# A change to a kernel

A Trainium2 kernel in Tile for eight cores. Each change is traced through the code before it is run; then its result is given, and at the end why.

## The inputs

From the reference program:

~~~python
D_MODEL = 1024
BATCH = 1
SEQ = 512
DEPTH = 2
GRID_W = 64
CTX_LEN = 256
EPS = 1e-6
CONV_DIM = 512
CONV_WIDTH = 31
MLSTM_HEADS = 4
MLSTM_QK = 64
MLSTM_V = 128
MLSTM_CHUNK = 64
AB_SIZES = (CONV_DIM, CONV_DIM, MLSTM_HEADS * MLSTM_QK, MLSTM_HEADS * MLSTM_QK,
            MLSTM_HEADS * MLSTM_V, MLSTM_HEADS * MLSTM_V, 4 * MLSTM_HEADS)
AB_IN = sum(AB_SIZES)
AB_OUT = CONV_DIM + MLSTM_HEADS * MLSTM_V
MLA_HEADS = 16
MLA_Q_LORA = 512
MLA_KV_LORA = 256
MLA_NOPE = 64
MLA_ROPE = 32
MLA_V = 64
MLA_QK = MLA_NOPE + MLA_ROPE
MLA_IN = MLA_Q_LORA + MLA_KV_LORA + MLA_ROPE
ROPE_BASE = 10000.0
ATTN_BLOCK = 128
FFN_DIM = 2816
FFN_CONV_WIDTH = 3
kernel_name = 'hybrid_conformer_mlstm_mla_prefix_dit'
~~~

The reference program's inputs, by name, type and shape, before any split over the cores:

~~~text
x: bfloat16 [1, 512, 1024]
c: bfloat16 [1, 1024]
ctx: bfloat16 [1, 256, 1024]
c_ctx: bfloat16 [1024]
ada_w: bfloat16 [2, 1024, 6144]
ada_b: bfloat16 [2, 6144]
ab_w_in: bfloat16 [1, 1024, 2576]
ab_gate_bias: bfloat16 [1, 16]
ab_conv_w: bfloat16 [1, 31, 512]
ab_conv_b: bfloat16 [1, 512]
ab_ln_g: bfloat16 [1, 512]
ab_ln_b: bfloat16 [1, 512]
ab_head_gain: bfloat16 [1, 512]
ab_w_out: bfloat16 [1, 1024, 1024]
mla_w_in: bfloat16 [1, 1024, 800]
mla_q_norm: bfloat16 [1, 512]
mla_kv_norm: bfloat16 [1, 256]
mla_w_uq: bfloat16 [1, 512, 1536]
mla_w_ukv: bfloat16 [1, 256, 2048]
mla_q_gain: bfloat16 [1, 96]
mla_k_gain: bfloat16 [1, 96]
mla_w_out: bfloat16 [1, 1024, 1024]
ffn_w_in: bfloat16 [2, 1024, 5632]
ffn_conv_w: bfloat16 [2, 3, 2816]
ffn_conv_b: bfloat16 [2, 2816]
ffn_w_out: bfloat16 [2, 2816, 1024]
~~~

## The kernel

This version passes the check below. Parts that the changes do not touch are left out, as marked.

~~~python
from contextlib import ExitStack
import numpy as np
import ml_dtypes
import concourse.bass as bass
from concourse import mybir
from concourse.kernels.custom_comms import mesh
BF = mybir.dt.bfloat16
F32 = mybir.dt.float32
F16 = mybir.dt.float16
ACT = mybir.ActivationFunctionType
ALU = mybir.AluOpType
AX = mybir.AxisListType
GROUPS = [list(range(8))]
EPS = 1e-6
NEG = -1.0e30
# ... lines 16 to 26 left out
def _tables():
# ... lines 28 to 33 left out
    inb = np.zeros((2, 128, 128), np.float32)
    big = np.zeros((2, 128, 4, 512), np.float32)
# ... lines 36 to 38 left out
        inb[d] = np.where((p[:, None] - p[None, :]) * s >= 0, 0.0, NEG)
# ... lines 40 to 48 left out
    pneg = np.where(p01 > 0, 0.0, NEG).astype(np.float32)
# ... lines 50 to 53 left out
    ], axis=2).astype(np.float32)
# ... lines 55 to 62 left out
    C = np.repeat(c.T, 2, axis=0).astype(np.float32)
    S = np.repeat(s.T, 2, axis=0).astype(np.float32)
# ... lines 65 to 71 left out
    R = np.zeros((96, 96), np.float32)
# ... lines 73 to 81 left out
def kernel(tc, ins, outs):
    nc = tc.nc
    tab = {k: nc.inline_tensor(v, name="tab" + k) for k, v in _tables().items()}
    pid = nc.sync.partition_id()
    head = pid // 2
    dirn = pid % 2
# ... lines 88 to 90 left out
    with tc.sbuf_pool(name="w", bufs=1) as wp, tc.sbuf_pool(name="wk", bufs=1) as wk, \
            tc.sbuf_pool(name="rot", bufs=2) as rot, ExitStack() as scope, tc.psum_pool(name="ps", bufs=4) as pp:
        def ps2(name="pp"):
            return pp.tile([128, 2, 512], F32, name=name, tag="pp")
        ld = nc.sync.dma_start
        lda = nc.scalar.dma_start
        s1 = scope.enter_context(tc.sbuf_pool(name="s1", bufs=1))
        def gate(dmas, after):
            tc.add_manual_dep(dmas.ins, after.ins.name, mybir.DependencyInfo(
                mybir.DependencyClass.Sync, mybir.DependencyReason.DATA), reason="load order")
        def collective(out, in_, stream=None, **kind):
            reducing = "reduce" in kind
            with tc.collective(replica_groups=GROUPS, shared_outs=[out], shared_ins=[in_] if reducing else [], sems=1, stream=stream) as cc:
                (recv,) = cc.sems
                inc = cc.remote_dma_broadcast_einops(out, in_, remote_sem=recv, **kind)
                trig = cc.last_trigger
                cc.wait_inc(recv, inc, acquire=[out], acquire_for_writing=[in_] if reducing else [])
            return trig
        xo = s1.tile([96, 1024], BF, name="xo")
        ld(out=xo[32:96, :], in_=ins["x"][0][bass.ds(pid * 64, 64), :])
        ld(out=xo[0:32, :], in_=ins["ctx"][0][bass.ds(pid * 32, 32), :])
        crow = wp.tile([16, 128], BF, name="crow")
        lda(out=crow[0:8, :], in_=ins["c"][0].rearrange("(k p) -> k p", p=128))
        lda(out=crow[8:16, :], in_=ins["c_ctx"][:].rearrange("(k p) -> k p", p=128))
        identb = wp.tile([128, 128], BF, name="identb")
        lda(out=identb[:], in_=tab["identb"][:, :])
        identh = wp.tile([128, 128], F16, name="identh")
        nc.vector.tensor_copy(identh[:], identb[:])
        ada01 = wp.tile([128, 8, 2, 128], BF, name="ada01")
        for ch in range(2):
            ld(out=ada01[:, :, ch, :], in_=ins["ada_w"][0].rearrange("(k p) n -> p k n", p=128)[:, :, bass.ds(pid * 128 + 1024 * ch, 128)])
        adab01 = wp.tile([1, 2, 128], BF, name="adab01")
        ld(out=adab01[:], in_=ins["ada_b"][0:1, :].rearrange("o (c n) -> o c n", n=1024)[:, 0:2, bass.ds(pid * 128, 128)])
        xc = s1.tile([96, 8, 128], BF, name="xc")
        ld(out=xc[32:96], in_=ins["x"][0].rearrange("(r t) n -> t r n", t=64)[:, :, bass.ds(pid * 128, 128)])
        ld(out=xc[0:32], in_=ins["ctx"][0].rearrange("(r t) n -> t r n", t=32)[:, :, bass.ds(pid * 128, 128)])
        wab = wp.tile([128, 8, 450], BF, name="wab")
        abw = ins["ab_w_in"][0].rearrange("(k p) n -> p k n", p=128)
        for dst, src, n in ((448, dirn * 8 + head + 2560, 1), (449, dirn * 8 + head + 2564, 1), (320, head * 128 + 1536, 128),
                            (192, head * 64 + 1024, 64), (256, head * 64 + 1280, 64),
                            (0, pid * 64 + 512, 64), (64, pid * 64 + 2048, 64), (128, pid * 64, 64)):
            ld(out=wab[:, :, dst:dst + n], in_=abw[:, :, bass.ds(src, n)])
        vrow = s1.tile([64, 128], BF, name="vrow")
# ... lines 134 to 163 stand in the diff
            ds = []
            for g in range(2):
                ds.append(ld(out=wi[:, :, g, :], in_=ins["ffn_w_in"][L].rearrange("(k p) n -> p k n", p=128)[:, :, bass.ds(pid * 352 + 2816 * g, 352)]))
            ds.append(ld(out=wo[:, 0:2, :], in_=ins["ffn_w_out"][L][0:256, :].rearrange("(k p) n -> p k n", p=128)))
            ds.append(ld(out=wo[0:96, 2, :], in_=ins["ffn_w_out"][L][256:352, :]))
# ... lines 169 to 181 stand in the diff
            ds.append(ld(out=ada0[:], in_=ins["ada_w"][0].rearrange("(k p) n -> p k n", p=128)[:, :, bass.ds(pid * 512 + 2048, 512)]))
            ada1 = wp.tile([128, 8, 768], BF, name="ada1", tag="t12")
            ds.append(ld(out=ada1[:], in_=ins["ada_w"][1].rearrange("(k p) n -> p k n", p=128)[:, :, bass.ds(pid * 768, 768)]))
            adab = wp.tile([1, 1280], BF, name="adab")
            ds.append(ld(out=adab[:, 0:512], in_=ins["ada_b"][0:1, bass.ds(pid * 512 + 2048, 512)]))
            ds.append(ld(out=adab[:, 512:1280], in_=ins["ada_b"][1:2, bass.ds(pid * 768, 768)]))
            abwo = wp.tile([128, 8, 1024], BF, name="abwo", tag="wo")
            ds.append(ld(out=abwo[:], in_=ins["ab_w_out"][0].rearrange("(k p) n -> p k n", p=128)))
# ... lines 190 to 199 stand in the diff
            wukv = wp.tile([128, 2, 256], BF, name="wukv")
            ds.append(ld(out=wukv[:], in_=ins["mla_w_ukv"][0].rearrange("(k p) n -> p k n", p=128)))
            ropeq = wp.tile([96, 2, 512], F16, name="ropeq")
            ds.append(ld(out=ropeq[64:96, :, :], in_=tab["ropeq"][:, :, :]))
            ropek = wp.tile([96, 2, 96], F32, name="ropek")
            ds.append(ld(out=ropek[64:96, :, :], in_=tab["ropek"][bass.ds(pid, 1), :, :, :].rearrange("o p a b -> (o p) a b")))
            rT = wp.tile([96, 96], BF, name="rT")
            ds.append(ld(out=rT[:], in_=tab["rT"][:, :]))
            rT2 = wp.tile([64, 64], BF, name="rT2")
            ds.append(ld(out=rT2[:], in_=tab["rT2"][:, :]))
            for d in ds:
# ... lines 211 to 222 stand in the diff
        nc.vector.memset(ones16[:], 16.0)
        onesf = wp.tile([128, 128], F32, name="onesf")
        nc.vector.memset(onesf[:], 1.0)
        epst = wp.tile([128, 1], F32, name="epst")
        nc.vector.memset(epst[:], EPS)
        lnsc = wp.tile([128, 1], F32, name="lnsc")
        nc.vector.memset(lnsc[:], float(-0.5 * np.log(96.0)))
        nc.scalar.preload_act_table_set("natural_log_exp_and_others")
        act = nc.scalar.activation
        V = nc.vector
# ... lines 233 to 238 stand in the diff
        rstd(rso_[:], rso_[:], 1024, rows=96)
        rsa = s1.tile([96, 8], F32, name="rsa")
        collective(rsa[:].rearrange("p (r o) -> p r o", o=1), rso_[:], repeat="R p f -> S p R f", stream="mods")
        cs = s1.tile([16, 128], F32, name="cs")
        act(cs[:], crow[:], ACT.Exp, scale=-1.0)
        V.tensor_scalar(cs[:], cs[:], 1.0, None, op0=ALU.add)
        V.reciprocal(cs[:], cs[:])
        csb = s1.tile([16, 128], F16, name="csb")
        V.tensor_tensor(csb[:], cs[:], crow[:], op=ALU.mult)
        pt = pp.tile([128, 1024], F16, name="ptc", tag="pp")
        nc.tensor.transpose(pt[:, 0:16], csb[:], identh[0:16, 0:16])
        scT = wp.tile([128, 2, 8], F16, name="scT")
        V.tensor_copy(scT[:].rearrange("p a b -> p (a b)"), pt[:, 0:16])
        pm = ps2()
        for ch in range(2):
            for k in range(8):
                nc.tensor.matmul(pm[:, 0, 2 * ch:2 * ch + 2], lhsT=ada01[:, k, ch, :], rhs=scT[:, :, k], start=k == 0, stop=False)
            nc.tensor.matmul(pm[:, 0, 2 * ch:2 * ch + 2], lhsT=adab01[:, ch, :], rhs=onesb[0:1, 0:2], start=False, stop=True)
        mod0 = wp.tile([128, 2, 2], F32, name="mod0")
        V.tensor_copy(mod0[:, 0, :], pm[:, 0, 0:2])
        V.tensor_scalar(mod0[:, 1, :], pm[:, 0, 2:4], 1.0, None, op0=ALU.add)
        xn = s1.tile([96, 8, 128], F16, name="xn")
        for r in range(8):
            if r % 2 == 0:
                act(xn[:, r, :], xc[:, r, :], ACT.Copy, scale=rsa[:, r:r + 1])
            else:
                V.tensor_scalar(xn[:, r, :], xc[:, r, :], rsa[:, r:r + 1], None, op0=ALU.mult)
        ptx = pp.tile([128, 8, 96], F16, name="ptx", tag="pp")
        for r in range(8):
            nc.tensor.transpose(ptx[:, r, :], xn[:, r, :], identh[0:96, 0:96])
# ... lines 269 to 279 stand in the diff
        vt = wp.tile([128, 64], F32, name="vt")
        V.tensor_copy(vt[:], ptv[:, 0:64])
        ptw = pp.tile([128, 1024], BF, name="ptw", tag="pp")
        nc.tensor.transpose(ptw[:, 0:31], cwrow[:].rearrange("k s c -> k (s c)"), identb[0:31, 0:31])
# ... lines 284 to 293 left out
        for pz in range(2):
            nc.gpsimd.tensor_tensor(cw[:, :, pz, :], dm[:].unsqueeze(1).to_broadcast([128, 16, 64]),
                                    wT[:, :, pz].unsqueeze(2).to_broadcast([128, 16, 64]), op=ALU.mult)
# ... lines 297 to 299 left out
        xT = wp.tile([128, 8, 96], F32, name="xT")
        V.tensor_copy(xT[:], pto[:])
        def mod(L, c, s, w, f0=0, nf=8):
            return mods[:, L, 8 * c + f0:8 * c + f0 + nf, s].unsqueeze(2).to_broadcast([128, nf, w])
        def proj(c0, n):
            p = ps2()
            for k in range(8):
                nc.tensor.matmul(p[0:n, 0, :], lhsT=wab[:, k, c0:c0 + n], rhs=hT0[:, k, 256:768], start=k == 0, stop=k == 7)
# ... lines 308 to 313 stand in the diff
        gb = s1.tile([128, 2], F32, name="gb")
        V.tensor_copy(gb[:], gbias[:])
        for half in range(2):
            p = ps2()
            for j in range(3):
                b = 3 * half + j
                o = p[:, 0, 130 * j:130 * j + 130]
                for k in range(8):
                    nc.tensor.matmul(o, lhsT=hT0[:, k, 128 * b:128 * b + 128], rhs=wab[:, k, 320:450], start=k == 0, stop=k == 7)
            v3 = p[:, 0, 0:390].rearrange("p (j n) -> p j n", n=130)
            V.tensor_tensor(gt[:, 3 * half:3 * half + 3, :], v3[:, :, 128:130], gb[:].unsqueeze(1).to_broadcast([128, 3, 2]), op=ALU.add)
            nc.scalar.copy(vt1[:, 3 * half:3 * half + 3, 0:128], v3[:, :, 0:128])
# ... lines 326 to 328 left out
        act(tmp6[:], tmp6[:], ACT.Exp, scale=-1.0)
        act(tmp6[:], tmp6[:], ACT.Ln, bias=1.0)
        V.scalar_tensor_tensor(lf[:], gt[:, :, 1], 0.0, tmp6[:], op0=ALU.min, op1=ALU.subtract)
        x36 = s1.tile([128, 6, 6], F32, name="x36")
        X6 = s1.tile([128, 6], F32, name="X6")
        V.tensor_tensor(x36[:], lf[:].unsqueeze(1).to_broadcast([128, 6, 6]), p01.rearrange("p (a b) -> p a b", a=6), op=ALU.mult)
        V.tensor_reduce(X6[:], x36[:], axis=AX.X, op=ALU.add)
        pB = ps2()
        nc.tensor.matmul(pB[:, 0, 0:6], lhsT=tri, rhs=lf[:], start=True, stop=False)
        nc.tensor.matmul(pB[:, 0, 0:6], lhsT=onesf[:], rhs=X6[:], start=False, stop=True)
        Bc = s1.tile([128, 6], F32, name="Bc")
        V.tensor_copy(Bc[:], pB[:, 0, 0:6])
        aj = s1.tile([128, 6], F32, name="aj")
        V.tensor_tensor(aj[:], gt[:, :, 0], Bc[:], op=ALU.subtract)
        def bcast_rows(col):
            p = ps2()
            for b in range(6):
                o = p[:, 0, 128 * (b - 2):128 * (b - 1)] if b >= 2 else p[:, 1, 128 * b:128 * b + 128]
                nc.tensor.transpose(o, col[:, b:b + 1].to_broadcast([128, 128]), identf[:])
            return p
        qT = s1.tile([64, 768], F16, name="qT")
        kT = s1.tile([64, 768], F16, name="kT")
        p = proj(192, 128)
# ... lines 352 to 357 stand in the diff
        act(sg[:, 256:768], pgo[0:64, 0, :], ACT.Sigmoid)
        act(sg[:, 0:256], pgo[0:64, 1, 0:256], ACT.Sigmoid)
        act(P[64:128, :, 1, 32:96], pgo[64:128, 0, :].rearrange("p (r t) -> p r t", t=64), ACT.Sigmoid)
        last_sig = act(P[64:128, :, 1, 0:32], pgo[64:128, 1, 0:256].rearrange("p (r t) -> p r t", t=32), ACT.Sigmoid)
        ld6 = nc.scalar.preload_act_table_set("natural_log_exp_and_others")
        nosync(ld6, last_sig, "table order")
        ul = s1.tile([128, 544], F16, name="ul")
# ... lines 365 to 387 stand in the diff
        nc.gpsimd.tensor_copy(ul[64:128, 14:526], ul[0:64, 15:527])
# ... lines 389 to 405 stand in the diff
        for j in range(16):
# ... lines 407 to 431 stand in the diff
            V.tensor_tensor(PT[:, jb, 0:512], p[:, 0, :], E[:, jb, 0:512], op=ALU.mult)
            if jb < 2:
                nc.tensor.matmul(p[:, 1, 0:256], lhsT=kT[:, 128 * jb:128 * jb + 128], rhs=qT[:, 0:256], start=True, stop=True)
                V.tensor_tensor(PT[:, jb, 512:768], p[:, 1, 0:256], E[:, jb, 512:768], op=ALU.mult)
        hd = s1.tile([128, 6, 128], F16, name="hd")
        den = s1.tile([128, 6], F32, name="den")
        for half in range(2):
            p = ps2()
            for jj in range(3):
# ... lines 441 to 443 left out
                for jb in range(nj):
                    c0 = 512 + 128 * b if b < 2 else 128 * (b - 2)
                    nc.tensor.matmul(o, lhsT=PT[:, jb, c0:c0 + 128], rhs=vt1[:, jb, :], start=jb == 0, stop=jb == nj - 1)
            v3 = p[:, 0, 0:387].rearrange("p (j n) -> p j n", n=129)
            dh = den[:, 3 * half:3 * half + 3]
            V.scalar_tensor_tensor(dh, v3[:, :, 128], -1.0, em[:, 3 * half:3 * half + 3], op0=ALU.mult, op1=ALU.max)
            V.tensor_tensor(dh, v3[:, :, 128], dh, op=ALU.max)
            V.reciprocal(dh, dh)
            V.tensor_tensor(hd[:, 3 * half:3 * half + 3, :], v3[:, :, 0:128], dh.unsqueeze(2).to_broadcast([128, 3, 128]), op=ALU.mult)
        pth = pp.tile([128, 768], F16, name="pth", tag="pp")
        for b in range(6):
            nc.tensor.transpose(pth[:, 128 * b:128 * b + 128], hd[:, b, :], identh[:])
# ... lines 456 to 464 stand in the diff
        V.tensor_copy(uT[64:128], Q[0:64, 1:8:2, 1, :])
        V.tensor_copy(so[0:64], Q[64:128, 0:8:2, 1, :])
        V.tensor_copy(so[64:128], Q[64:128, 1:8:2, 1, :])
        hs = s1.tile([128, 4, 96], F32, name="hs", tag="kT")
        V.tensor_tensor(hs[:], Q[:, 0:8:2, 0, :], Q[:, 1:8:2, 0, :], op=ALU.add)
# ... lines 470 to 473 left out
        pl = ps2()
        for m in range(4):
            nc.tensor.matmul(pl[:, 0, 0:96], lhsT=onesb[:], rhs=uT[:, m, :], start=m == 0, stop=m == 3)
        for m in range(4):
            nc.tensor.matmul(pl[:, 0, 96:192], lhsT=onesb[:], rhs=usq[:, m, :], start=m == 0, stop=m == 3)
        nc.tensor.matmul(pl[:, 1, 0:384], lhsT=onesb[:], rhs=hsq[:].rearrange("p a b -> p (a b)"), start=True, stop=True)
        mu = s1.tile([128, 96], F32, name="mu")
        var = s1.tile([128, 96], F32, name="var")
        V.tensor_scalar(mu[:], pl[:, 0, 0:96], 1.0 / 512, None, op0=ALU.mult)
        V.tensor_tensor(var[:], mu[:], mu[:], op=ALU.mult)
        V.scalar_tensor_tensor(var[:], pl[:, 0, 96:192], 1.0 / 512, var[:], op0=ALU.mult, op1=ALU.subtract)
# ... lines 485 to 496 left out
        act(sl[:], sl[:], ACT.Exp, scale=-1.0)
        act(sl[:], sl[:], ACT.Ln, bias=1.0)
        act(sl[:], sl[:], ACT.Exp, scale=-1.0)
        V.tensor_tensor(mix[:, 0:4, :], un[:], sl[:], op=ALU.mult)
        V.tensor_tensor(hs[:], hs[:], hr[:], op=ALU.mult)
        for m in range(4):
            V.scalar_tensor_tensor(mix[:, 4 + m, :], hs[:, m, :], vt[:, 8 + m:9 + m], so[:, m, :], op0=ALU.mult, op1=ALU.mult)
        def out_proj(w, rhs_list, WT):
            p = ps2()
            for f in range(8):
                o = p[:, f // 4, (f % 4) * WT:(f % 4) * WT + WT]
# ... lines 508 to 510 left out
        def segs(WT):
            return ((1, 0, 32), (0, 32, 64)) if WT == 96 else ((0, 0, 64),)
        def resid_psum(xin, p, L, c, WT, xoff):
            t = wk.tile([128, 8, 96], F32, name="rtmp", tag="rtmp")
            for bank in range(2):
                y = p[:, bank, 0:4 * WT].rearrange("p (f t) -> p f t", t=WT)
# ... lines 517 to 527 stand in the diff
            p = ps2()
            for f in range(8):
                nc.tensor.matmul(p[:, 0, 0:WT], lhsT=onesb[:], rhs=sq[:, f, 0:WT], start=f == 0, stop=f == 7)
            rr = wk.tile([128, 96], F32, name="rr", tag="rr")
            rstd(rr[:, 0:WT], p[:, 0, 0:WT], 1024)
            t = wk.tile([128, 8, 96], F32, name="rtmp", tag="rtmp")
            V.tensor_tensor(t[:, :, 0:WT], xin, rr[:, 0:WT].unsqueeze(1).to_broadcast([128, 8, WT]), op=ALU.mult)
            for s, o, w in segs(WT):
                V.tensor_tensor(t[:, :, o:o + w], t[:, :, o:o + w], mod(L, c + 1, s, w), op=ALU.mult)
                V.tensor_tensor(out[:, :, o:o + w], t[:, :, o:o + w], mod(L, c, s, w), op=ALU.add)
        y = out_proj(abwo, [mix[:, k, :] for k in range(8)], 96)
        resid_psum(xT[:], y, 0, 2, 96, 0)
        def ffn(L, xin, WT):
            hm = wk.tile([128, 8, 96], F16, name=f"hm{L}")
            modnorm(xin, L, 3, WT, hm)
            hT = wk.tile([128, 8, 8, WT], F16, name=f"hT{L + 1}", tag="A")
# ... lines 544 to 550 stand in the diff
            msz = (128, 128, 96)
            last = None
            for mt in range(3):
                n = msz[mt]
                cg = [vt[0:n, o0 + (2 * i + mt if mt < 2 else 6 + i):o0 + (2 * i + mt if mt < 2 else 6 + i) + 1] for i in range(3)]
                cb = vt[0:n, o0 + 9 + mt:o0 + 10 + mt]
                pg, pv = ps2(), ps2()
                for bank, ntok, w, o in sg_:
                    for g, p in ((0, pg), (1, pv)):
                        for k in range(8):
                            nc.tensor.matmul(p[0:n, bank, 0:ntok], lhsT=fwi[L][:, k, g, 128 * mt:128 * mt + n], rhs=hT[:, :, k, o:o + w], start=k == 0, stop=k == 7)
                for bank, ntok, w, o in sg_:
                    t = rot.tile([128, 512], F32, name="cv")
                    g = pg[0:n, bank, 0:ntok]
                    act(t[0:n, 0:ntok], g, ACT.Identity, scale=cg[1], bias=cb)
                    V.scalar_tensor_tensor(t[0:n, 1:ntok], g[:, 0:ntok - 1], cg[0], t[0:n, 1:ntok], op0=ALU.mult, op1=ALU.add)
                    V.scalar_tensor_tensor(t[0:n, 0:ntok - 1], g[:, 1:ntok], cg[2], t[0:n, 0:ntok - 1], op0=ALU.mult, op1=ALU.add)
                    ge = rot.tile([128, 512], F16, name="ge")
                    last = act(ge[0:n, 0:ntok], t[0:n, 0:ntok], ACT.Gelu_apprx_tanh)
                    a0 = 0 if bank == 0 else 512
# ... lines 571 to 582 stand in the diff
                        for mt in range(3):
                            n = msz[mt]
# ... lines 585 to 596 stand in the diff
        h1 = s2.tile([128, 8, 96], F16, name="h1")
        modnorm(xT[:], 1, 0, 96, h1)
        M6 = s2.tile([128, 544], F16, name="M6")
        nc.gpsimd.memset(M6[:], 0.0)
        pq = ps2()
        for m in range(4):
            for k in range(8):
                nc.tensor.matmul(pq[:, 0, 64 * m:64 * m + 64], lhsT=mwi[:, k, 128 * m:128 * m + 128], rhs=h1[:, k, 32:96], start=k == 0, stop=k == 7)
        pk = ps2()
        for m in range(2):
            for k in range(8):
                nc.tensor.matmul(pk[:, 0, 96 * m:96 * m + 96], lhsT=mwi[:, k, 512 + 128 * m:640 + 128 * m], rhs=h1[:, k, :], start=k == 0, stop=k == 7)
        for k in range(8):
            nc.tensor.matmul(pk[0:96, 1, 0:96], lhsT=mwi[:, k, 704:800], rhs=h1[:, k, :], start=k == 0, stop=k == 7)
# ... lines 611 to 614 left out
        act(M6[0:32, 448:544], pk[64:96, 1, 0:96], ACT.Square, scale=0.25)
        pn = ps2()
        for m in range(4):
            nc.tensor.matmul(pn[:, 0, 0:64], lhsT=onesb[:], rhs=sqq[:, 64 * m:64 * m + 64], start=m == 0, stop=m == 3)
        for m in range(2):
            nc.tensor.matmul(pn[:, 1, 0:96], lhsT=onesb[:], rhs=sqk[:, 96 * m:96 * m + 96], start=m == 0, stop=m == 1)
# ... lines 621 to 624 left out
        for m in range(4):
            V.scalar_tensor_tensor(M6[:, 64 * m:64 * m + 64], pq[:, 0, 64 * m:64 * m + 64], vt[:, 12 + m:13 + m], rq[:], op0=ALU.mult, op1=ALU.mult)
        for m in range(2):
            V.scalar_tensor_tensor(M6[:, 256 + 96 * m:352 + 96 * m], pk[:, 0, 96 * m:96 * m + 96], vt[:, 16 + m:17 + m], rk[:], op0=ALU.mult, op1=ALU.mult)
        gk = s2.tile([96, 96], F16, name="gk")
        act(gk[:], pk[0:96, 1, 0:96], ACT.Copy, scale=vt[0:96, 19:20])
        nc.tensor.matmul(pk[0:96, 1, 128:224], lhsT=rT[:], rhs=gk[:], start=True, stop=True)
        kt1 = s2.tile([96, 2, 96], F32, name="kt1")
        V.tensor_tensor(kt1[64:96, 0, :], pk[64:96, 1, 128:224], ropek[64:96, 1, :], op=ALU.mult)
# ... lines 634 to 640 stand in the diff
        vv = s2.tile([128, 2, 6, 128], F16, name="vv")
        nc.gpsimd.memset(vv[:], 1.0)
        for b0 in range(0, 6, 3):
            p = ps2()
            for j in range(3):
                b = b0 + j
                for m in range(2):
                    nc.tensor.matmul(p[:, 0, 128 * j:128 * j + 128], lhsT=ckc[:, m].rearrange("p r t -> p (r t)")[:, 128 * b:128 * b + 128],
                                     rhs=wukv[:, m, :].rearrange("p (h n) -> p h n", h=2)[:, :, 64:128], start=m == 0, stop=m == 1)
            v4 = p[:, 0, 0:384].rearrange("p (j h n) -> p j h n", j=3, h=2)
            nc.scalar.copy(vv[:, 0, b0:b0 + 3, 0:64], v4[:, :, 0, :])
            nc.scalar.copy(vv[:, 1, b0:b0 + 3, 64:128], v4[:, :, 1, :])
        at = s2.tile([128, 512], F16, name="at")
        for h in range(2):
# ... lines 655 to 657 left out
            p = ps2()
            for k in range(4):
                nc.tensor.matmul(p[0:96, 0, :], lhsT=wuq[:, k, 96 * h:96 * h + 96], rhs=MA[:, :, 64 * k:64 * k + 64], start=k == 0, stop=k == 3)
# ... lines 661 to 667 left out
            rr = rot2.tile([96, 512], F32, name="rrq")
# ... lines 669 to 705 left out
            for kb in range(6):
                p = ps2()
                nc.tensor.matmul(p[:, 0, :], lhsT=kf[:, 128 * kb:128 * kb + 128], rhs=qa[:, :], start=True, stop=True)
                pe = rot2.tile([128, 512], F16, name="pe")
                act(pe[:], p[:, 0, :], ACT.Exp)
# ... lines 711 to 714 left out
            act(rd[vr, :], rd[vr, :], ACT.Exp, scale=-1.0)
            V.tensor_tensor(at[vr, :], po[vr, 0, :], rd[vr, :], op=ALU.mult)
        ar8 = s2.tile([128, 8, 64], F16, name="ar8")
        mesh.tile_mesh_alltoall_device(tc, ar8[:], at[:].rearrange("p (s t) -> p s t", t=64), replica_groups=GROUPS)
        y = out_proj(W["mwo"], [ar8[:, k, :] for k in range(8)], 64)
        xl = wp.tile([128, 8, 64], F32, name="xl")
# ... lines 721 to 724 left out
        V.tensor_copy(xb[:], xl[:])
        pf = pp.tile([128, 8, 128], BF, name="pf", tag="pp")
        for f in range(8):
            nc.tensor.transpose(pf[0:64, f, :], xb[:, f, :], identb[:])
# ... lines 729 to 735 stand in the diff
            nc.sync.dma_start(out=ov[:, :, 512 * hf:512 * hf + 512], in_=FA[64 * hf:64 * hf + 64, :, :])
~~~

## The check

Each version is built for the chip and then run in the instruction-level simulator with its race detector on. The run must end, and the outputs must be finite and agree with the reference within bounds. A version can fail by a data race, a semaphore race, a deadlock, NaN or inf, wrong values, a read of memory that it has not written, or a refusal by the build. The simulator fills memory that was never written with NaN and refuses most reads of bytes that still belong to an earlier tile. Tile gives a tile its slot at its first write; tiles of one tag take their slots in the order in which the code first writes them, while other ready work may be reordered; a deadlock over slots is found when the kernel is built.

## Change 1, to the kernel above

~~~diff
--- before.py
+++ after.py
@@ -134,30 +134,37 @@
         nc.vector.memset(vrow[:], 0.0)
         cwrow = s1.tile([31, 2, 64], BF, name="cwrow")
         for s in range(2):
-            lda(out=cwrow[:, s, :], in_=ins["ab_conv_w"][0])
-        lda(out=vrow[0:4, :], in_=ins["ab_ln_g"][0].rearrange("(k p) -> k p", p=128))
-        lda(out=vrow[4:8, :], in_=ins["ab_ln_b"][0].rearrange("(k p) -> k p", p=128))
-        lda(out=vrow[8:12, :], in_=ins["ab_head_gain"][0].rearrange("(k p) -> k p", p=128))
-        lda(out=vrow[12:16, :], in_=ins["mla_q_norm"][0].rearrange("(k p) -> k p", p=128))
-        lda(out=vrow[16:18, :], in_=ins["mla_kv_norm"][0].rearrange("(k p) -> k p", p=128))
-        lda(out=vrow[18:19, 0:96], in_=ins["mla_q_gain"][:, :])
-        lda(out=vrow[19:20, 0:96], in_=ins["mla_k_gain"][:, :])
+            ld(out=cwrow[:, s, :], in_=ins["ab_conv_w"][0])
+        ld(out=vrow[0:4, :], in_=ins["ab_ln_g"][0].rearrange("(k p) -> k p", p=128))
+        ld(out=vrow[4:8, :], in_=ins["ab_ln_b"][0].rearrange("(k p) -> k p", p=128))
+        ld(out=vrow[8:12, :], in_=ins["ab_head_gain"][0].rearrange("(k p) -> k p", p=128))
+        ld(out=vrow[12:16, :], in_=ins["mla_q_norm"][0].rearrange("(k p) -> k p", p=128))
+        ld(out=vrow[16:18, :], in_=ins["mla_kv_norm"][0].rearrange("(k p) -> k p", p=128))
+        ld(out=vrow[18:19, 0:96], in_=ins["mla_q_gain"][:, :])
+        ld(out=vrow[19:20, 0:96], in_=ins["mla_k_gain"][:, :])
         for s in range(2):
-            lda(out=vrow[20:21, 64 * s:64 * s + 64], in_=ins["ab_conv_b"][:, :])
-            lda(out=vrow[45:46, 32 * s:32 * s + 32], in_=ins["mla_q_gain"][:, 64:96])
-            lda(out=vrow[46:47, 64 * s:64 * s + 64], in_=ins["mla_q_gain"][:, 0:64])
-            lda(out=vrow[47:48, 64 * s:64 * s + 64], in_=ins["mla_k_gain"][:, 0:64])
+            ld(out=vrow[20:21, 64 * s:64 * s + 64], in_=ins["ab_conv_b"][:, :])
+            ld(out=vrow[45:46, 32 * s:32 * s + 32], in_=ins["mla_q_gain"][:, 64:96])
+            ld(out=vrow[46:47, 64 * s:64 * s + 64], in_=ins["mla_q_gain"][:, 0:64])
+            ld(out=vrow[47:48, 64 * s:64 * s + 64], in_=ins["mla_k_gain"][:, 0:64])
         VB = 21
         for L in range(2):
             o = VB + 12 * L
-            lda(out=vrow[o:o + 6, :], in_=ins["ffn_conv_w"][L][:, 0:256].rearrange("i (m n) -> i m n", n=128))
-            lda(out=vrow[o + 6:o + 9, 0:96], in_=ins["ffn_conv_w"][L][:, 256:352])
-            lda(out=vrow[o + 9:o + 11, :], in_=ins["ffn_conv_b"][L][0:256].rearrange("(m n) -> m n", n=128))
-            lda(out=vrow[o + 11:o + 12, 0:96], in_=ins["ffn_conv_b"][L:L + 1, 256:352])
+            ld(out=vrow[o:o + 6, :], in_=ins["ffn_conv_w"][L][:, 0:256].rearrange("i (m n) -> i m n", n=128))
+            ld(out=vrow[o + 6:o + 9, 0:96], in_=ins["ffn_conv_w"][L][:, 256:352])
+            ld(out=vrow[o + 9:o + 11, :], in_=ins["ffn_conv_b"][L][0:256].rearrange("(m n) -> m n", n=128))
+            ld(out=vrow[o + 11:o + 12, 0:96], in_=ins["ffn_conv_b"][L:L + 1, 256:352])
+        gbias = wp.tile([128, 2], BF, name="gbias")
+        for i in range(2):
+            ld(out=gbias[:, i:i + 1], in_=ins["ab_gate_bias"][0:1, bass.ds(dirn * 8 + head + 4 * i, 1)].to_broadcast([128, 1]))
+        dirt = wp.tile([128, 328], F32, name="dirt")
+        ld(out=dirt[:], in_=tab["dirtab"][bass.ds(dirn, 1), :, :].rearrange("o p n -> (o p) n"))
+        identf = wp.tile([128, 128], F32, name="identf")
+        ld(out=identf[:], in_=tab["identf"][:, :])
         fwi, fwo = [], []
         W = {}
         def load_ffn(L):
-            wi = wp.tile([128, 8, 2, 352], BF, name=f"fwi{L}", tag="t12" if L else "fwi0")
+            wi = wp.tile([128, 8, 2, 352], BF, name=f"fwi{L}", tag="fwi")
             wo = wp.tile([128, 3, 1024], BF, name=f"fwo{L}", tag="t8" if L else "fwo0")
             fwi.append(wi)
             fwo.append(wo)
@@ -169,13 +176,6 @@
             return ds
         def load_g1(after):
             ds = []
-            gbias = wp.tile([128, 2], BF, name="gbias")
-            for i in range(2):
-                ds.append(ld(out=gbias[:, i:i + 1], in_=ins["ab_gate_bias"][0:1, bass.ds(dirn * 8 + head + 4 * i, 1)].to_broadcast([128, 1])))
-            dirt = wp.tile([128, 328], F32, name="dirt")
-            ds.append(ld(out=dirt[:], in_=tab["dirtab"][bass.ds(dirn, 1), :, :].rearrange("o p n -> (o p) n")))
-            identf = wp.tile([128, 128], F32, name="identf")
-            ds.append(ld(out=identf[:], in_=tab["identf"][:, :]))
             big = wp.tile([128, 4, 512], BF, name="big")
             ds.append(ld(out=big[:].rearrange("p a b -> p (a b)"), in_=tab["bigmask"][bass.ds(dirn, 1), :, :].rearrange("o p n -> (o p) n")))
             ada0 = wp.tile([128, 8, 512], BF, name="ada0", tag="t8")
@@ -190,10 +190,10 @@
             ds += load_ffn(0)
             for d in ds:
                 gate(d, after)
-            W.update(gbias=gbias, dirt=dirt, identf=identf, big=big, ada0=ada0, ada1=ada1, adab=adab, abwo=abwo)
+            W.update(big=big, ada0=ada0, ada1=ada1, adab=adab, abwo=abwo)
         def load_g2(after):
             ds = []
-            mwi = wp.tile([128, 8, 800], BF, name="mwi")
+            mwi = wp.tile([128, 8, 800], BF, name="mwi", tag="t12")
             ds.append(ld(out=mwi[:], in_=ins["mla_w_in"][0].rearrange("(k p) n -> p k n", p=128)))
             wuq = wp.tile([128, 4, 192], BF, name="wuq")
             ds.append(ld(out=wuq[:], in_=ins["mla_w_uq"][0].rearrange("(k p) n -> p k n", p=128)))
@@ -211,12 +211,15 @@
                 gate(d, after)
             W.update(mwi=mwi, wuq=wuq, wukv=wukv, ropeq=ropeq, ropek=ropek, rT=rT, rT2=rT2)
         def load_g3(after):
-            ds = load_ffn(1)
+            ds = []
             mwo = wp.tile([128, 8, 1024], BF, name="mwo", tag="wo")
             ds.append(ld(out=mwo[:], in_=ins["mla_w_out"][0].rearrange("(k p) n -> p k n", p=128)))
             for d in ds:
                 gate(d, after)
             W.update(mwo=mwo)
+        def load_g4(after):
+            for d in load_ffn(1):
+                gate(d, after)
         onesb = wp.tile([128, 128], BF, name="onesb")
         nc.vector.memset(onesb[:], 1.0)
         ones16 = wp.tile([32, 96], BF, name="ones16")
@@ -233,6 +236,12 @@
         def rstd(out, ssum, n, rows=128, bias=0.0):
             act(out, ssum, ACT.Ln, scale=1.0 / n, bias=epst[0:rows, :])
             return act(out, out, ACT.Exp, scale=-0.5, bias=bias)
+        warmb = wp.tile([128, 512], BF, name="warmb")
+        nc.gpsimd.memset(warmb[:], 0.0)
+        def warm(n):
+            p = ps2("warm")
+            for i in range(n):
+                nc.tensor.matmul(p[:, i % 2, :], lhsT=onesb[:], rhs=warmb[:], start=True, stop=True)
         junk = s1.tile([96, 1024], BF, name="junk")
         rso_ = s1.tile([96, 1], F32, name="rs_own")
         act(junk[:], xo[:], ACT.Square, accum_out=rso_[:])
@@ -269,11 +278,10 @@
         h0 = s1.tile([128, 768], F16, name="h0")
         V.tensor_scalar(h0[:, 0:256].rearrange("p (r t) -> p r t", t=32), ptx[:, :, 0:32], mod0[:, 1, 1:2], mod0[:, 0, 1:2], op0=ALU.mult, op1=ALU.add)
         V.tensor_scalar(h0[:, 256:768].rearrange("p (r t) -> p r t", t=64), ptx[:, :, 32:96], mod0[:, 1, 0:1], mod0[:, 0, 0:1], op0=ALU.mult, op1=ALU.add)
-        hT0 = wk.tile([128, 8, 768], F16, name="hT0", tag="B")
+        hT0 = wk.tile([128, 8, 768], F16, name="hT0", tag="A")
         trig0 = collective(hT0[:], h0[:], repeat="R p f -> S p R f")
         load_g1(trig0)
-        identf, big, adab, ada0, ada1, abwo = (W[k] for k in ("identf", "big", "adab", "ada0", "ada1", "abwo"))
-        dirt, gbias = W["dirt"], W["gbias"]
+        big, adab, ada0, ada1, abwo = (W[k] for k in ("big", "adab", "ada0", "ada1", "abwo"))
         tri, inb, p01, pneg = dirt[:, 0:128], dirt[:, 128:256], dirt[:, 256:292], dirt[:, 292:328]
         ptv = pp.tile([128, 1024], BF, name="ptv", tag="pp")
         nc.tensor.transpose(ptv[:, 0:64], vrow[:], identb[0:64, 0:64])
@@ -308,6 +316,7 @@
             for k in range(8):
                 nc.tensor.matmul(p[0:n, 1, 0:256], lhsT=wab[:, k, c0:c0 + n], rhs=hT0[:, k, 0:256], start=k == 0, stop=k == 7)
             return p
+        warm(10)
         vt1 = s1.tile([128, 6, 129], F16, name="vt1")
         V.memset(vt1[:, :, 128:129], 1.0)
         gt = s1.tile([128, 6, 2], F32, name="gt")
@@ -352,6 +361,20 @@
         for (a, b, bank, n) in ((256, 768, 0, 512), (0, 256, 1, 256)):
             nc.scalar.copy(qT[:, a:b], p[0:64, bank, 0:n])
             nc.scalar.mul(kT[:, a:b], p[64:128, bank, 0:n], 0.125)
+        pa = bcast_rows(aj)
+        am = s1.tile([128, 128], F32, name="am")
+        bm = s1.tile([128, 6], F32, name="bm")
+        Mi = s1.tile([128, 6], F32, name="Mi")
+        for b in range(6):
+            src = pa[:, 0, 128 * (b - 2):128 * (b - 1)] if b >= 2 else pa[:, 1, 128 * b:128 * b + 128]
+            V.tensor_tensor_reduce(am[:], src, inb, 1.0, NEG, ALU.add, ALU.max, Mi[:, b:b + 1])
+        for lo, nb, bank in ((2, 4, 0), (0, 2, 1)):
+            V.tensor_reduce(bm[:, lo:lo + nb], pa[:, bank, 0:128 * nb].rearrange("p (a b) -> p a b", a=nb), axis=AX.X, op=ALU.max)
+        V.tensor_tensor(x36[:], bm[:].unsqueeze(1).to_broadcast([128, 6, 6]), pneg.rearrange("p (a b) -> p a b", a=6), op=ALU.add)
+        V.tensor_reduce(X6[:], x36[:], axis=AX.X, op=ALU.max)
+        V.scalar_tensor_tensor(Mi[:], Mi[:], 0.0, X6[:], op0=ALU.max, op1=ALU.max)
+        nM = s1.tile([128, 6], F32, name="nM")
+        V.tensor_scalar(nM[:], Mi[:], -1.0, None, op0=ALU.mult)
         P = s1.tile([128, 8, 2, 96], F16, name="P")
         sg = s1.tile([64, 768], F16, name="sg")
         pgo = proj(0, 128)
@@ -365,23 +388,9 @@
         uc = s1.tile([128, 288], F16, name="uc")
         nc.gpsimd.memset(ul[:], 0.0)
         nc.gpsimd.memset(uc[:], 0.0)
-        pa = bcast_rows(aj)
-        am = s1.tile([128, 128], F32, name="am")
-        bm = s1.tile([128, 6], F32, name="bm")
-        Mi = s1.tile([128, 6], F32, name="Mi")
-        for b in range(6):
-            src = pa[:, 0, 128 * (b - 2):128 * (b - 1)] if b >= 2 else pa[:, 1, 128 * b:128 * b + 128]
-            V.tensor_tensor_reduce(am[:], src, inb, 1.0, NEG, ALU.add, ALU.max, Mi[:, b:b + 1])
-        for lo, nb, bank in ((2, 4, 0), (0, 2, 1)):
-            V.tensor_reduce(bm[:, lo:lo + nb], pa[:, bank, 0:128 * nb].rearrange("p (a b) -> p a b", a=nb), axis=AX.X, op=ALU.max)
-        V.tensor_tensor(x36[:], bm[:].unsqueeze(1).to_broadcast([128, 6, 6]), pneg.rearrange("p (a b) -> p a b", a=6), op=ALU.add)
-        V.tensor_reduce(X6[:], x36[:], axis=AX.X, op=ALU.max)
-        V.scalar_tensor_tensor(Mi[:], Mi[:], 0.0, X6[:], op0=ALU.max, op1=ALU.max)
         em = s1.tile([128, 6], F32, name="em")
         V.tensor_tensor(em[:], Mi[:], Bc[:], op=ALU.add)
         act(em[:], em[:], ACT.Exp, scale=-1.0)
-        nM = s1.tile([128, 6], F32, name="nM")
-        V.tensor_scalar(nM[:], Mi[:], -1.0, None, op0=ALU.mult)
         pa2 = proj(128, 64)
         V.tensor_tensor(ul[0:64, 15:527], pa2[0:64, 0, :], sg[:, 256:768], op=ALU.mult)
         V.tensor_tensor(uc[0:64, 15:271], pa2[0:64, 1, 0:256], sg[:, 0:256], op=ALU.mult)
@@ -389,17 +398,21 @@
         nc.gpsimd.tensor_copy(uc[64:128, 14:270], uc[0:64, 15:271])
         pM = bcast_rows(nM)
         E = wk.tile([128, 6, 768], F16, name="E", tag="C")
-        for jb in range(6):
-            q = jb % 4 if jb < 2 else jb - 2
-            if jb < 2:
-                act(E[:, jb, 0:512], pM[:, 0, :], ACT.Exp, bias=aj[:, jb:jb + 1])
-                ar = rot.tile([128, 512], F32, name="ar")
-                V.scalar_tensor_tensor(ar[:, 0:256], pM[:, 1, 0:256], aj[:, jb:jb + 1], big[:, jb, 0:256], op0=ALU.add, op1=ALU.add)
-                act(E[:, jb, 512:768], ar[:, 0:256], ACT.Exp)
+        Ms = s1.tile([128, 512], F32, name="Ms")
+        nc.scalar.copy(Ms[:], pM[:, 0, :])
+        for jb in range(2):
+            ar = rot.tile([128, 512], F32, name="ar")
+            V.scalar_tensor_tensor(ar[:, 0:256], pM[:, 1, 0:256], aj[:, jb:jb + 1], big[:, jb, 0:256], op0=ALU.add, op1=ALU.add)
+            act(E[:, jb, 512:768], ar[:, 0:256], ACT.Exp)
+            act(E[:, jb, 0:512], pM[:, 0, :], ACT.Exp, bias=aj[:, jb:jb + 1])
+        for jb in range(2, 6):
+            if jb % 2:
+                ar = rot.tile([128, 512], F32, name="arp")
+                nc.gpsimd.tensor_tensor(ar[:], Ms[:], big[:, jb - 2, :], op=ALU.add)
             else:
                 ar = rot.tile([128, 512], F32, name="ar")
-                V.scalar_tensor_tensor(ar[:], pM[:, 0, :], aj[:, jb:jb + 1], big[:, jb - 2, :], op0=ALU.add, op1=ALU.add)
-                act(E[:, jb, 0:512], ar[:], ACT.Exp)
+                V.tensor_tensor(ar[:], pM[:, 0, :], big[:, jb - 2, :], op=ALU.add)
+            act(E[:, jb, 0:512], ar[:], ACT.Exp, bias=aj[:, jb:jb + 1])
         pc = ps2()
         for j in range(16):
             nc.tensor.matmul(pc[:, 0, 0:256], lhsT=cw[:, j, :, :].rearrange("p a b -> p (a b)"), rhs=ul[:, 2 * j:2 * j + 512:2], start=j == 0, stop=j == 15)
@@ -407,25 +420,9 @@
             nc.tensor.matmul(pc[:, 1, 0:128], lhsT=cw[:, j, :, :].rearrange("p a b -> p (a b)"), rhs=uc[:, 2 * j:2 * j + 256:2], start=j == 0, stop=j == 15)
         for pz in range(2):
             rr = slice(64 * pz, 64 * pz + 64)
-            V.tensor_scalar(P[0:64, :, 1, 32 + pz:96:2], pc[rr, 0, 0:256].rearrange("p (r t) -> p r t", t=32), vt[rr, 20:21], None, op0=ALU.add)
-            V.tensor_scalar(P[0:64, :, 1, pz:32:2], pc[rr, 1, 0:128].rearrange("p (r t) -> p r t", t=16), vt[rr, 20:21], None, op0=ALU.add)
-        pm2 = ps2()
-        modm = s1.tile([128, 10, 2], F32, name="modm")
-        for m in range(10):
-            w = ada0 if m < 4 else ada1
-            c0 = 128 * m if m < 4 else 128 * (m - 4)
-            for k in range(8):
-                nc.tensor.matmul(pm2[:, 0, 2 * m:2 * m + 2], lhsT=w[:, k, c0:c0 + 128], rhs=scT[:, :, k], start=k == 0, stop=False)
-            nc.tensor.matmul(pm2[:, 0, 2 * m:2 * m + 2], lhsT=adab[:, 128 * m:128 * m + 128], rhs=onesb[0:1, 0:2], start=False, stop=True)
-        V.tensor_copy(modm[:].rearrange("p a b -> p (a b)"), pm2[:, 0, 0:20])
-        modr = s1.tile([128, 8, 10, 2], F32, name="modr")
-        collective(modr[:].rearrange("p r a b -> p r (a b)"), modm[:].rearrange("p a b -> p (a b)"), repeat="R p f -> S p R f", stream="mods")
-        mods = wp.tile([128, 2, 48, 2], F32, name="mods")
-        V.tensor_copy(mods[:, 0, 16:48, :].rearrange("p (r m) s -> p r m s", m=4), modr[:, :, 0:4, :])
-        V.tensor_copy(mods[:, 1, :, :].rearrange("p (r m) s -> p r m s", m=6), modr[:, :, 4:10, :])
-        for L, c in ((0, 4), (1, 1), (1, 4)):
-            V.tensor_scalar(mods[:, L, 8 * c:8 * c + 8, :], mods[:, L, 8 * c:8 * c + 8, :], 1.0, None, op0=ALU.add)
-        PT = s1.tile([128, 6, 768], F16, name="PT")
+            act(P[0:64, :, 1, 32 + pz:96:2], pc[rr, 0, 0:256].rearrange("p (r t) -> p r t", t=32), ACT.Identity, bias=vt[rr, 20:21])
+            act(P[0:64, :, 1, pz:32:2], pc[rr, 1, 0:128].rearrange("p (r t) -> p r t", t=16), ACT.Identity, bias=vt[rr, 20:21])
+        PT = E
         for jb in range(6):
             p = ps2()
             nc.tensor.matmul(p[:, 0, :], lhsT=kT[:, 128 * jb:128 * jb + 128], rhs=qT[:, 256:768], start=True, stop=True)
@@ -456,9 +453,23 @@
         V.tensor_copy(P[:, :, 0, 0:32], pth[:, 0:256].rearrange("p (r t) -> p r t", t=32))
         V.tensor_copy(P[:, :, 0, 32:96], pth[:, 256:768].rearrange("p (r t) -> p r t", t=64))
         Q = s1.tile([128, 8, 2, 96], F16, name="Q")
-        trigA = collective(Q[:].rearrange("p r a t -> p r (a t)"), P[:].rearrange("p r a t -> p r (a t)"), rearrange="R p S f -> S p R f")
-        load_g2(trigA)
-        mwi, wuq, wukv, ropeq, ropek, rT = (W[k] for k in ("mwi", "wuq", "wukv", "ropeq", "ropek", "rT"))
+        collective(Q[:].rearrange("p r a t -> p r (a t)"), P[:].rearrange("p r a t -> p r (a t)"), rearrange="R p S f -> S p R f")
+        pm2 = ps2()
+        modm = s1.tile([128, 10, 2], F32, name="modm")
+        for m in range(10):
+            w = ada0 if m < 4 else ada1
+            c0 = 128 * m if m < 4 else 128 * (m - 4)
+            for k in range(8):
+                nc.tensor.matmul(pm2[:, 0, 2 * m:2 * m + 2], lhsT=w[:, k, c0:c0 + 128], rhs=scT[:, :, k], start=k == 0, stop=False)
+            nc.tensor.matmul(pm2[:, 0, 2 * m:2 * m + 2], lhsT=adab[:, 128 * m:128 * m + 128], rhs=onesb[0:1, 0:2], start=False, stop=True)
+        V.tensor_copy(modm[:].rearrange("p a b -> p (a b)"), pm2[:, 0, 0:20])
+        modr = s1.tile([128, 8, 10, 2], F32, name="modr")
+        collective(modr[:].rearrange("p r a b -> p r (a b)"), modm[:].rearrange("p a b -> p (a b)"), repeat="R p f -> S p R f", stream="mods")
+        mods = wp.tile([128, 2, 48, 2], F32, name="mods")
+        V.tensor_copy(mods[:, 0, 16:48, :].rearrange("p (r m) s -> p r m s", m=4), modr[:, :, 0:4, :])
+        V.tensor_copy(mods[:, 1, :, :].rearrange("p (r m) s -> p r m s", m=6), modr[:, :, 4:10, :])
+        for L, c in ((0, 4), (1, 1), (1, 4)):
+            V.tensor_scalar(mods[:, L, 8 * c:8 * c + 8, :], mods[:, L, 8 * c:8 * c + 8, :], 1.0, None, op0=ALU.add)
         uT = s1.tile([128, 4, 96], F16, name="uT")
         so = s1.tile([128, 4, 96], F16, name="so")
         V.tensor_copy(uT[0:64], Q[0:64, 0:8:2, 1, :])
@@ -517,11 +528,11 @@
                 for s, o, w in segs(WT):
                     V.tensor_tensor(t[:, 4 * bank:4 * bank + 4, o:o + w], y[:, :, o:o + w], mod(L, c, s, w, 4 * bank, 4), op=ALU.mult)
             V.tensor_tensor(xin, xin, t[:, :, 0:WT], op=ALU.add)
-        def resid_sb(xin, r, L, c, WT):
-            t = wk.tile([128, 8, 96], F32, name="rtmp", tag="rtmp")
+        def resid_sb(xin, r, L, c, WT, f0, nf):
+            t = wk.tile([128, 2, 96], F32, name="rtq", tag="rtq")
             for s, o, w in segs(WT):
-                V.tensor_tensor(t[:, :, o:o + w], r[:, :, o:o + w], mod(L, c, s, w), op=ALU.mult)
-            V.tensor_tensor(xin, xin, t[:, :, 0:WT], op=ALU.add)
+                V.tensor_tensor(t[:, 0:nf, o:o + w], r[:, :, o:o + w], mod(L, c, s, w, f0, nf), op=ALU.mult)
+            V.tensor_tensor(xin, xin, t[:, 0:nf, 0:WT], op=ALU.add)
         def modnorm(xin, L, c, WT, out):
             sq = wk.tile([128, 8, 96], BF, name="sq", tag="sq")
             act(sq[:, :, 0:WT], xin, ACT.Square)
@@ -544,7 +555,9 @@
             trigF = collective(hT[:].rearrange("p r f t -> p r (f t)"), hm[:, :, 0:WT].rearrange("p f t -> p (f t)") if WT == 96 else hm[:, 0:8, 0:WT],
                                repeat="R p f -> S p R f" if WT == 96 else "R p f t -> S p R (f t)")
             if L == 0:
+                load_g2(trigF)
                 load_g3(trigF)
+            warm(10)
             sg_ = [(0, 512, 64, WT - 64)] + ([(1, 256, 32, 0)] if WT == 96 else [])
             o0 = VB + 12 * L
             actT = wk.tile([128, 3, 768], F16, name="actT", tag="actT")
@@ -571,12 +584,12 @@
                     V.tensor_tensor(actT[0:n, mt, a0:a0 + ntok], pv[0:n, bank, 0:ntok], ge[0:n, 0:ntok], op=ALU.mult)
             pre = nc.scalar.preload_act_table_set("natural_log_exp_and_others")
             nosync(pre, last, "table order")
-            rs = []
-            RSI = wk.tile([128, 2, 8, 4, WT], F16, name=f"rsi{L}", tag="B")
-            RSO = wk.tile([128, 8, WT], F16, name=f"rso{L}")
-            for hf in range(2):
-                for f4 in range(4):
-                    f = 4 * hf + f4
+            rso = []
+            for hf in range(4):
+                RSI = wk.tile([128, 8, 2, WT], F16, name=f"rsi{L}{hf}", tag=f"B{hf}")
+                RSO = wk.tile([128, 2, WT], F16, name=f"rso{L}{hf}")
+                for f2 in range(2):
+                    f = 2 * hf + f2
                     p = ps2()
                     for bank, ntok, w, o in sg_:
                         a0 = 0 if bank == 0 else 512
@@ -585,12 +598,15 @@
                             nc.tensor.matmul(p[:, bank, 0:ntok], lhsT=fwo[L][0:n, mt, 128 * f:128 * f + 128], rhs=actT[0:n, mt, a0:a0 + ntok], start=mt == 0, stop=mt == 2)
                         src = p[:, bank, 0:ntok].rearrange("p (r t) -> p r t", t=w)
                         if bank == 0 and f % 2 == 0:
-                            nc.scalar.copy(RSI[:, hf, :, f4, o:o + w], src)
+                            nc.scalar.copy(RSI[:, :, f2, o:o + w], src)
                         else:
-                            V.tensor_copy(RSI[:, hf, :, f4, o:o + w], src)
-            mesh.tile_mesh_reducescatter_device(tc, RSO[:].rearrange("p (h f) t -> p h f t", h=2), RSI[:], "R p h S f t -> S p h f t", replica_groups=GROUPS)
-            resid_sb(xin, RSO, L, 5, WT)
+                            V.tensor_copy(RSI[:, :, f2, o:o + w], src)
+                collective(RSO[:], RSI[:], reduce="R p S f t -> S p f t", op=ALU.add, stream=f"rs{hf % 2}")
+                rso.append(RSO)
+            for hf in range(4):
+                resid_sb(xin[:, 2 * hf:2 * hf + 2, :], rso[hf], L, 5, WT, 2 * hf, 2)
         ffn(0, xT[:], 96)
+        mwi, wuq, wukv, ropeq, ropek, rT = (W[k] for k in ("mwi", "wuq", "wukv", "ropeq", "ropek", "rT"))
         scope.close()
         s2 = scope.enter_context(tc.sbuf_pool(name="s2", bufs=1, reuse_waits="tile"))
         rot2 = scope.enter_context(tc.sbuf_pool(name="rot2", bufs=2, reuse_waits="tile"))
@@ -634,7 +650,8 @@
         V.scalar_tensor_tensor(kt1[64:96, 1, :], pk[64:96, 1, 0:96], vt[64:96, 19:20], ropek[64:96, 0, :], op0=ALU.mult, op1=ALU.mult)
         V.tensor_tensor(M6[64:96, 448:544], kt1[64:96, 0, :], kt1[64:96, 1, :], op=ALU.add)
         MA = wk.tile([128, 8, 544], F16, name="MA", tag="C")
-        mesh.tile_mesh_allgather_device(tc, MA[:], M6[:], "R p f -> S p R f", replica_groups=GROUPS)
+        trigM = collective(MA[:], M6[:], repeat="R p f -> S p R f")
+        load_g4(trigM)
         ckc = s2.tile([128, 2, 8, 96], F16, name="ckc")
         for m in range(2):
             nc.gpsimd.tensor_copy(ckc[:, m], MA[:, :, 256 + 96 * m:352 + 96 * m])
@@ -729,7 +746,7 @@
         fo = s2.tile([128, 512], BF, name="fo")
         for hf in range(2):
             V.tensor_copy(fo[64 * hf:64 * hf + 64, :].rearrange("p (f n) -> p f n", f=4), pf[0:64, 4 * hf:4 * hf + 4, :])
-        FA = wk.tile([128, 8, 512], BF, name="FA", tag="B")
+        FA = wk.tile([128, 8, 512], BF, name="FA", tag="C")
         mesh.tile_mesh_allgather_device(tc, FA[:], fo[:], "R p f -> S p R f", replica_groups=GROUPS)
         ov = outs[0][0].rearrange("(r t) n -> t r n", t=64)
         for hf in range(2):
~~~

### Trace

1. Hunks in order.
 - Small vector loads move from `lda` to `ld`; `gbias`, `dirt`, `identf` leave `load_g1` for the body; both `fwi` layers share tag "fwi".
 - `load_g1` loses those loads; `mwi` joins tag "t12" with `ada1`; `load_g3` loses the layer-1 FFN weights, which a new `load_g4` loads.
 - New `warmb` and `warm(n)`.
 - `hT0` moves from tag "B" to "A"; `warm(10)` follows.
 - The `pa`/`Mi`/`nM` block moves ahead of the sigmoids.
 - E's loop is rewritten with `Ms` and a GpSimd add; the conv bias moves to ScalarE; `PT = E`.
 - The `modm`/`mods` block moves after the Q collective; `load_g2` moves into `ffn(0)`.
 - `resid_sb` takes feature slices; the FFN reduce is cut into four collectives on tags "B0" to "B3".
 - The MA gather uses `collective`; FA moves to tag "C".

2. Names. `tri, inb, p01, pneg = dirt[...]`, `bcast_rows` (`identf`) and `V.tensor_copy(gb[:], gbias[:])` now find body variables whose `ld` calls stand earlier. The unpack after `load_g1` asks for `big, adab, ada0, ada1, abwo`, all in the new `W.update`. `mwi` and its companions are unpacked after `ffn(0, xT[:], 96)`, and `load_g2(trigF)` has run inside that call; the first printed use is `pq`. `W["mwo"]` is set by `load_g3` there too. `fwi[1]` is appended by `load_g4(trigM)`. The `ffn(1)` call is left out, but it needs `xl`, which is created after the all-to-all, hence after `load_g4`. Every name is bound.

3. Vector rows: `nc.vector.memset(vrow[:], 0.0)` comes before the row DMAs in code. Changing the issuing queue leaves a write-after-write pair on one tile, which Tile orders by semaphore. `ptv` reads afterwards.

4. Could a weight slot be overwritten early or wait for ever? Tag t12: `ada1` is 8*768*2 = 12288 bytes, `mwi` 8*800*2 = 12800, so the slot is 12800. First writes are `ada1` in `load_g1`, then `mwi` in `load_g2`. `ada1`'s last reader is the `pm2` loop with m=9, written before `ffn(0)`; nothing in it depends on `mwi`. The release therefore comes without a cycle. Tag fwi: layer 0 is read by `ffn(0)`'s matmuls, and layer 1 is gated on `trigM`, which needs M6, which needs `ffn(0)`'s result. Tag t8: `ada0`, then `fwo1`, again after `pm2`. Tag wo: `abwo` is read by `out_proj` before `trigF`, then `mwo` is loaded. No load stands ahead of something its own release requires.

5. Tag A: `hT0` is 8*768*2 = 12288 bytes, layer 0's `hT` 8*8*96*2 = 12288. The last reader of `hT0` is `proj(128, 64)`; `hT` is written by a collective after the whole mLSTM phase. Could a peer's write reach this core's slot while it still reads `hT0`? `shared_outs=[out]` declares the destination to the collective, and layer 1's `hT` already followed layer 0's in this slot by the same call. The peer's `hm` also needs this core's part of Q, whose P depends on `pa2` through `ul` and `pc`; that chain closes it for this pair of tiles.

6. Tag C: E (6*768*2 = 9216), MA (8704), FA (8192), first written in that order. E's last readers are now the PT matmuls feeding `hd`; MA comes two collectives later. MA's printed readers are `ckc` and the wuq matmuls, both upstream of `at`, and FA is filled after `ffn(1)`. Sequential.

7. `PT = E`: for jb=0, `V.tensor_tensor(PT[:, 0, 0:512], p, E[:, 0, 0:512])` reads and writes identical addresses elementwise, with one PSUM input. For jb=0 and 1, columns 512:768 are handled likewise. For jb=2 to 5 only 0:512 is written and read: b<2 takes c0 = 512+128b, and its `nj` line is left out but unchanged, as is the PT region written. No element is multiplied twice.

8. E values. Before, jb=2 gave exp(pM + aj + big). Now `ar = pM + big` and `act(..., Exp, bias=aj[:, jb:jb+1])` gives the same sum. jb=3 and 5 use `Ms`, copied from bank 0 of pM, and `nc.gpsimd.tensor_tensor` sees only SBUF: F32 `Ms`, BF `big`, F32 `ar`. GpSimd's PSUM prohibition is respected. Index `big[:, jb - 2]` runs 0 to 3. ScalarE and VectorE both read pM's bank; the Trainium skill's PSUM page says even two readers on one bank and quadrant collide, but Tile serializes same-bank pairs of two engines in one tensor. "arp" and "ar" have two buffers each, released by the Exp.

9. The moved max block: `x36` and `X6` are rewritten after `matmul(pB, rhs=X6)`, a tracked hazard. `pa` needs `aj`, computed above. `em` reads `Mi` and `Bc`, both still present; `nM` is ready before `bcast_rows(nM)`.

10. Conv bias: for pz=1, input `pc[64:128]`, bias `vt[64:128, 20:21]`, output `P[0:64]`. Input and bias share a partition range, the output starts at 0, and the old VectorE form had the same shift. Output `32+1:96:2` has 32 columns by 8 rows, matching 256 elements. Identity with an AP bias is already used in `ffn`.

11. `warm(10)`: i=0 to 9 alternate banks 0 and 1 with 512 F32 columns, exactly one 2 KiB bank each, and `start=True`. `onesb` and `warmb` are both BF and both set. The tile has no reader; its release waits on its matmuls only. Could it starve the four "pp" slots? Tiles before it (`ptv`, `ptw`, `pto`; in `ffn`, modnorm's `p`) are drained by copies or `rstd` that need nothing later.

12. mods move: `pm2` reads `ada0`, `ada1`, `adab`, `scT`, all in wp; the first use of `mods` is `resid_psum(xT[:], y, 0, 2, 96, 0)`, below. The "mods" stream keeps its order on every core: `rsa`, then `modr`.

13. Reduce pieces. RSI [128,8,2,WT] against "R p S f t" gives p=128, S=8, f=2; RSO [128,2,WT] fits "S p f t". f = 2*hf+f2 runs 0,1; 2,3; 6,7 at hf=3. Columns 0:32 come from bank 1 and 32:96 from bank 0, so all 96 are filled; with WT=64, 0:64 is filled. Is RSI protected when layer 1 reuses tag B0 while peers may read it? The helper's printed branch passes `shared_ins=[in_]` and `acquire_for_writing=[in_]`, made for that. Each call has its own `sems=1`; hf=0 and 2 share stream "rs0" in one order on all cores. Library internals are not printed. Four RSO tiles have four names, so all stay live until `resid_sb`.

14. `resid_sb(xin[:, 2*hf:2*hf+2, :], rso[hf], L, 5, WT, 2*hf, 2)`: `mod` returns [128,2,w] from 40+2hf; at hf=3 it takes 46:48 of 48. `rtq` is [128,2,96]. Shapes match.

15. Space: four B tags at 3072 equal the old 12288; RSO is 3072 in total as before. `mwi` and PT free 12800 and 9216 against 512 + 2048 + 1024 + 4096 + 768 added. Usage falls.

16. Nothing traced ends in a fault. The riskiest new access is the split reduce's sharing of RSI and RSO across cores, closed by `shared_ins=[in_] if reducing` with `acquire_for_writing`; next is the reuse of t12 by `mwi`, closed by the `pm2` reads standing before `load_g2`. The forecast is a pass, with residual doubt over the reduce path of the helper.

Verdict before the run: it passes the check (chance of passing: 81 in 100).

### Result

The version passed the check.

## Why change 1 passed

A near version was refused by the build:

~~~text
ValueError: Not enough space for pool "s1" with 46.75 kb per partition, max_allocated=0 in MemoryType.SB. There was 45.5 kb per partition left
Pool allocated at kernel.py:108
~~~

From that version to this one:

~~~diff
--- before.py
+++ after.py
@@ -165,5 +165,5 @@
         W = {}
         def load_ffn(L):
-            wi = wp.tile([128, 8, 2, 352], BF, name=f"fwi{L}", tag="t12" if L else "fwi0")
+            wi = wp.tile([128, 8, 2, 352], BF, name=f"fwi{L}", tag="fwi")
             wo = wp.tile([128, 3, 1024], BF, name=f"fwo{L}", tag="t8" if L else "fwo0")
             fwi.append(wi)
@@ -194,5 +194,5 @@
         def load_g2(after):
             ds = []
-            mwi = wp.tile([128, 8, 800], BF, name="mwi")
+            mwi = wp.tile([128, 8, 800], BF, name="mwi", tag="t12")
             ds.append(ld(out=mwi[:], in_=ins["mla_w_in"][0].rearrange("(k p) n -> p k n", p=128)))
             wuq = wp.tile([128, 4, 192], BF, name="wuq")
@@ -212,5 +212,5 @@
             W.update(mwi=mwi, wuq=wuq, wukv=wukv, ropeq=ropeq, ropek=ropek, rT=rT, rT2=rT2)
         def load_g3(after):
-            ds = load_ffn(1)
+            ds = []
             mwo = wp.tile([128, 8, 1024], BF, name="mwo", tag="wo")
             ds.append(ld(out=mwo[:], in_=ins["mla_w_out"][0].rearrange("(k p) n -> p k n", p=128)))
@@ -218,4 +218,7 @@
                 gate(d, after)
             W.update(mwo=mwo)
+        def load_g4(after):
+            for d in load_ffn(1):
+                gate(d, after)
         onesb = wp.tile([128, 128], BF, name="onesb")
         nc.vector.memset(onesb[:], 1.0)
@@ -420,5 +423,5 @@
             act(P[0:64, :, 1, 32 + pz:96:2], pc[rr, 0, 0:256].rearrange("p (r t) -> p r t", t=32), ACT.Identity, bias=vt[rr, 20:21])
             act(P[0:64, :, 1, pz:32:2], pc[rr, 1, 0:128].rearrange("p (r t) -> p r t", t=16), ACT.Identity, bias=vt[rr, 20:21])
-        PT = s1.tile([128, 6, 768], F16, name="PT")
+        PT = E
         for jb in range(6):
             p = ps2()
@@ -648,5 +651,6 @@
         V.tensor_tensor(M6[64:96, 448:544], kt1[64:96, 0, :], kt1[64:96, 1, :], op=ALU.add)
         MA = wk.tile([128, 8, 544], F16, name="MA", tag="C")
-        mesh.tile_mesh_allgather_device(tc, MA[:], M6[:], "R p f -> S p R f", replica_groups=GROUPS)
+        trigM = collective(MA[:], M6[:], repeat="R p f -> S p R f")
+        load_g4(trigM)
         ckc = s2.tile([128, 2, 8, 96], F16, name="ckc")
         for m in range(2):
~~~

SBUF space is the place where the near version's build broke. The message gives the deciding rule: pool "s1" asked for 46.75 kb per partition with 45.5 kb left, a shortfall of 1.25 kb.

Two edits answer it. `PT = E` drops a [128, 6, 768] F16 tile from s1: 6*768*2 = 9216 bytes, so by arithmetic s1 needs 37.75 kb. `mwi` with tag="t12" gives up its own 12800 bytes, while that slot grows from `ada1`'s 12288 to 12800, a net 12288. `fwi1` (11264 bytes) fits `fwi0`'s slot exactly. By this count either saving covers the 1.25 kb that s1 lacked; the pools opened after s1 are not in this count, and neither was run alone.

The savings hold only if nothing shared is needed twice. `V.tensor_tensor(PT[:, jb, 0:512], p[:, 0, :], E[:, jb, 0:512], op=ALU.mult)` reads and writes the same elements once. `ada1` is last read by the `pm2` matmuls, which stand before `ffn(0, xT[:], 96)`, inside which `load_g2(trigF)` loads `mwi`.

The split reduce holds because it is a pull: each peer reads this core's RSI, and `acquire_for_writing=[in_]` makes later writes of RSI's bytes, such as layer 1's on the same tag, wait for the counted reads.

On a chip. No chip run of this version is shown, and a pass in the simulator leaves that open.

The trace in hindsight. The forecast was right. Steps 4, 7 and 15 decided it: slot order, the in-place product, and 22016 bytes freed against 8448 added.

Step 15 is false in "RSO is 3072 in total as before": layer 0 takes 4*384 = 1536 and layer 1 takes 4*256 = 1024, 2560 both before and after. Step 6 is false in "MA comes two collectives later": after the PT matmuls come Q, `modr`, `hT` and four reduces, so MA's is the eighth.

Step 11 rested partly on left-out lines for the draining of `ptw`; the copy of `pto` into `xT` is printed. Step 13 left the library's internals open. Step 16 is false in counting RSO as shared across cores: in this pull only RSI is accessed by peers, and each core fills its own RSO. The pass settles the doubt over the reduce path for the simulator only.

To carry over. When a change adds staging tiles and pays for them by sharing slots, add the bytes per partition on both sides, then check for each shared slot that the old tile's last reader comes before the new tile's first write, or that an in-place operation touches each element once.
